# Value projection of the HGRN heads done for all four heads at once, with its buffers moved into the shared slot ring and the head stages reordered

A Trainium2 kernel in Tile, reviewed for correctness before it was run.

## The reference

~~~python
import math
import jax, jax.numpy as jnp
from jax import lax
import numpy as np
D_MODEL = 1024
BATCH = 1
SEQ = 2048
DEPTH = 1
MIX_WIDTH = D_MODEL
HG_HEADS = 4
HG_DK = 128
HG_DV = 128
HG_KEY_WIDTH = HG_HEADS * HG_DK
HG_VAL_WIDTH = HG_HEADS * HG_DV
HG_CHUNK = 64
ATT_HEADS = 8
ATT_KV_HEADS = 2
ATT_GROUP = ATT_HEADS // ATT_KV_HEADS
ATT_HD = 64
ATT_Q_WIDTH = ATT_HEADS * ATT_HD
ATT_KV_WIDTH = ATT_KV_HEADS * ATT_HD
WINDOW = 128
ATT_BLOCK = 128
HG_COLS = 2 * HG_KEY_WIDTH + 2 * HG_VAL_WIDTH
ATT_COLS = ATT_Q_WIDTH + 2 * ATT_KV_WIDTH
IN_COLS = HG_COLS + ATT_COLS
D_FF = 2816
CONV_W = 3
EPS = 1e-6
kernel_name = "hymba_hgrn2_swa_sink_convffn"
def rmsnorm(x, w, eps=EPS):
    xf = x.astype(jnp.float32)
    inv = lax.rsqrt(jnp.mean(xf * xf, axis=-1, keepdims=True) + eps)
    return (xf * inv * w.astype(jnp.float32)).astype(x.dtype)
def hgrn2_chunkwise(q, k, v, log_f):
    B, S, H, DK = q.shape
    DV = v.shape[-1]
    n = S // HG_CHUNK
    def to_chunks(a):
        return a.astype(jnp.float32).reshape(B, n, HG_CHUNK, H, a.shape[-1]).transpose(1, 0, 3, 2, 4)
    qc, kc, vc, gc = to_chunks(q), to_chunks(k), to_chunks(v), to_chunks(log_f)
    causal = jnp.tril(jnp.ones((HG_CHUNK, HG_CHUNK), dtype=bool))[:, :, None]
    def step(state, inp):
        qi, ki, vi, gi = inp
        b = jnp.cumsum(gi, axis=2)
        rel = b[:, :, :, None, :] - b[:, :, None, :, :]
        decay = jnp.exp(jnp.where(causal, rel, -jnp.inf))
        scores = jnp.einsum('bhtk,bhsk,bhtsk->bhts', qi, ki, decay)
        intra = jnp.einsum('bhts,bhsv->bhtv', scores, vi)
        inter = jnp.einsum('bhtk,bhkv->bhtv', qi * jnp.exp(b), state)
        b_last = b[:, :, -1:, :]
        new_state = state * jnp.exp(b_last)[:, :, 0, :, None] + jnp.einsum(
            'bhsk,bhsv->bhkv', ki * jnp.exp(b_last - b), vi)
        return new_state, intra + inter
    state0 = jnp.zeros((B, H, DK, DV), jnp.float32)
    _, out = lax.scan(step, state0, (qc, kc, vc, gc))
    return out.transpose(1, 0, 3, 2, 4).reshape(B, S, H, DV)
def sliding_window_attention_with_sinks(q, k, v, sinks):
    B, S = q.shape[0], q.shape[1]
    nb = S // ATT_BLOCK
    scale = 1.0 / math.sqrt(ATT_HD)
    qb = q.astype(jnp.float32).reshape(B, nb, ATT_BLOCK, ATT_KV_HEADS, ATT_GROUP, ATT_HD)
    def band_keys(a):
        ap = jnp.pad(a.astype(jnp.float32), ((0, 0), (ATT_BLOCK, 0), (0, 0), (0, 0)))
        ap = ap.reshape(B, nb + 1, ATT_BLOCK, ATT_KV_HEADS, ATT_HD)
        return jnp.concatenate([ap[:, :-1], ap[:, 1:]], axis=2)
    kb, vb = band_keys(k), band_keys(v)
    scores = jnp.einsum('bnqhgd,bnkhd->bnhgqk', qb, kb) * scale
    qi = jnp.arange(ATT_BLOCK)[:, None]
    kj = jnp.arange(2 * ATT_BLOCK)[None, :]
    dist = qi + ATT_BLOCK - kj
    band = (dist >= 0) & (dist < WINDOW)
    key_pos = jnp.arange(nb)[:, None] * ATT_BLOCK + jnp.arange(2 * ATT_BLOCK)[None, :] - ATT_BLOCK
    mask = band[None] & (key_pos >= 0)[:, None, :]
    scores = jnp.where(mask[None, :, None, None], scores, -jnp.inf)
    sink = sinks.astype(jnp.float32).reshape(ATT_KV_HEADS, ATT_GROUP)[None, None, :, :, None, None]
    m = jnp.maximum(jnp.max(scores, axis=-1, keepdims=True), sink)
    p = jnp.exp(scores - m)
    denom = jnp.sum(p, axis=-1, keepdims=True) + jnp.exp(sink - m)
    out = jnp.einsum('bnhgqk,bnkhd->bnqhgd', p / denom, vb)
    return out.reshape(B, S, ATT_HEADS * ATT_HD)
def causal_depthwise_conv(a, w, b):
    C = a.shape[-1]
    y = lax.conv_general_dilated(
        a, w[:, None, :].astype(a.dtype), window_strides=(1,), padding=[(CONV_W - 1, 0)],
        dimension_numbers=('NWC', 'WIO', 'NWC'), feature_group_count=C)
    return y + b.astype(a.dtype)
def setup_inputs(seed: int = 0) -> dict:
    key = jax.random.key(seed)
    ks = jax.random.split(key, 16)
    f32 = jnp.float32
    nrm = lambda k, shape, s: jax.random.normal(k, shape, f32) * s
    return {
        "x": jax.random.normal(ks[0], (BATCH, SEQ, D_MODEL), f32),
        "norm_mix_w": 1.0 + nrm(ks[1], (DEPTH, D_MODEL), 0.02),
        "w_in": nrm(ks[2], (DEPTH, D_MODEL, IN_COLS), D_MODEL ** -0.5),
        "b_attn": nrm(ks[3], (DEPTH, ATT_COLS), 0.02),
        "lb_logits": nrm(ks[4], (DEPTH + 1, HG_KEY_WIDTH), 0.1),
        "hg_norm_w": 1.0 + nrm(ks[5], (DEPTH, HG_DV), 0.02),
        "sinks": nrm(ks[6], (DEPTH, ATT_HEADS), 0.5),
        "w_out": nrm(ks[7], (DEPTH, MIX_WIDTH, D_MODEL), MIX_WIDTH ** -0.5),
        "norm_ffn_w": 1.0 + nrm(ks[8], (DEPTH, D_MODEL), 0.02),
        "w_gate": nrm(ks[9], (DEPTH, D_MODEL, D_FF), D_MODEL ** -0.5),
        "w_up": nrm(ks[10], (DEPTH, D_MODEL, D_FF), D_MODEL ** -0.5),
        "conv_w": nrm(ks[11], (DEPTH, CONV_W, D_FF), CONV_W ** -0.5),
        "conv_b": nrm(ks[12], (DEPTH, D_FF), 0.02),
        "w_down": nrm(ks[13], (DEPTH, D_FF, D_MODEL), D_FF ** -0.5),
        "final_norm_w": 1.0 + nrm(ks[14], (D_MODEL,), 0.02),
    }
def reference(x, norm_mix_w, w_in, b_attn, lb_logits, hg_norm_w, sinks, w_out,
              norm_ffn_w, w_gate, w_up, conv_w, conv_b, w_down, final_norm_w):
    B, S, _ = x.shape
    lb_all = jnp.cumsum(jax.nn.softmax(lb_logits.astype(jnp.float32), axis=0), axis=0)[:DEPTH]
    h = x
    for l in range(DEPTH):
        u = rmsnorm(h, norm_mix_w[l])
        proj = u @ w_in[l]
        hq, hf, hi, hg, att = jnp.split(
            proj, [HG_KEY_WIDTH, 2 * HG_KEY_WIDTH, 2 * HG_KEY_WIDTH + HG_VAL_WIDTH, HG_COLS], axis=-1)
        lb = lb_all[l]
        f = lb + (1.0 - lb) * jax.nn.sigmoid(hf.astype(jnp.float32))
        log_f = jnp.log(f).reshape(B, S, HG_HEADS, HG_DK)
        k_hg = (1.0 - f).reshape(B, S, HG_HEADS, HG_DK)
        q_hg = hq.astype(jnp.float32).reshape(B, S, HG_HEADS, HG_DK) * (HG_DK ** -0.5)
        v_hg = hi.reshape(B, S, HG_HEADS, HG_DV)
        o_hg = hgrn2_chunkwise(q_hg, k_hg, v_hg, log_f)
        o_hg = rmsnorm(o_hg, hg_norm_w[l]).reshape(B, S, HG_VAL_WIDTH)
        o_hg = (o_hg * jax.nn.silu(hg.astype(jnp.float32))).astype(h.dtype)
        att = att + b_attn[l]
        aq, ak, av = jnp.split(att, [ATT_Q_WIDTH, ATT_Q_WIDTH + ATT_KV_WIDTH], axis=-1)
        o_att = sliding_window_attention_with_sinks(
            aq.reshape(B, S, ATT_HEADS, ATT_HD),
            ak.reshape(B, S, ATT_KV_HEADS, ATT_HD),
            av.reshape(B, S, ATT_KV_HEADS, ATT_HD),
            sinks[l]).astype(h.dtype)
        mix = jnp.concatenate([o_hg, o_att], axis=-1)
        h = h + mix @ w_out[l]
        v = rmsnorm(h, norm_ffn_w[l])
        gate = causal_depthwise_conv(v @ w_gate[l], conv_w[l], conv_b[l])
        h = h + (jax.nn.silu(gate) * (v @ w_up[l])) @ w_down[l]
    return rmsnorm(h, final_norm_w)
_drawn_inputs = setup_inputs
def setup_inputs(seed=0):
    import zlib
    import numpy as np
    out = dict(_drawn_inputs(seed))
    spreads = {}
    factors = {'norm_mix_w': 2.805,
     'b_attn': 12.252,
     'hg_norm_w': 5.616,
     'sinks': 64.0,
     'norm_ffn_w': 4.266,
     'conv_b': 5.941,
     'final_norm_w': 23.56}
    for name, (base, spread) in spreads.items():
        noise = np.random.default_rng([zlib.crc32(name.encode()), seed]).standard_normal(out[name].shape)
        drawn = base * np.exp(spread * noise) if base else spread * noise
        out[name] = __import__('jax').numpy.asarray(drawn.astype(out[name].dtype))
    for name, factor in factors.items():
        out[name] = (out[name] * factor).astype(out[name].dtype)
    return out
~~~

## The kernel before

This version passed the check below.

Parts that the change does not touch are left out, as marked.

~~~python
import math
from contextlib import ExitStack
import concourse.bass as bass
import concourse.tile as tile
from concourse import mybir
from concourse._compat import with_exitstack
F32 = mybir.dt.float32
F32R = mybir.dt.float32r
U32 = mybir.dt.uint32
I32 = mybir.dt.int32
AF = mybir.ActivationFunctionType
ALU = mybir.AluOpType
AX = mybir.AxisListType
PSUM = bass.MemoryType.PSUM
P = 128
D = 1024
KT = D // P
S = 2048
HALF = 1024
NH = S // HALF
TT = HALF // P
NB = HALF // 512
HG = 4
ATT_J = 4
HD = 64
FF = 2816
FT = FF // P
EPS = 1e-6
PIECES = [2, 2, 2, 2, 2, 1]
OPS = ["B11", "T1", "B21", "T2", "T3", "B22", "T4"]
QUADS = ["A11", "A12", "A21", "A22"]
PRODUCTS = [("P1", "A11", "B11"), ("P5", "S1", "T1"), ("P6", "S2", "T2"), ("P3", "S4", "B22"),
            ("P7", "S3", "T3"), ("P2", "A12", "B21"), ("P4", "A22", "T4")]
AFTER = {2: 'po'}
LEVELS = [1, 2, 4, 8, 16, 32, 64]
NEG = -1.0e30
UT = 7
RAW = 3
VB = 2
@with_exitstack
def hymba_layer(ctx: ExitStack, tc: tile.TileContext, a: dict, out: bass.AP):
    nc = tc.nc
    def pool(name, bufs=1, space=None, stack=ctx, **kw):
        if space is not None:
            kw["space"] = space
        return stack.enter_context(tc.tile_pool(name=name, bufs=bufs, **kw))
    cp = pool("const")
    xp = pool("x")
    wp = pool("w")
    hp = pool("h")
    sp = pool("small", bufs=2)
    dp = pool("dram", space=bass.MemoryType.DRAM)
    mmp = pool("mm", bufs=4, space=PSUM)
    hgp = pool("hgp", bufs=2, space=PSUM)
    atp = pool("atp", bufs=2, space=PSUM)
    spaces = {"mm": mmp, "hg": hgp, "at": atp}
    def ps(kind, name):
        return spaces[kind].tile([P, 512], F32, tag=kind, name=name)
    aux = ("hg", "at")
    def halves():
        return [(b, slice(b * 512, (b + 1) * 512)) for b in range(NB)]
    nmw = cp.tile([P, KT], F32, name="nmw")
    nc.scalar.dma_start(nmw, a["norm_mix_w"])
    ones = cp.tile([P, P], F32, name="ones")
    nc.vector.memset(ones, 1.0)
    warm = cp.tile([P, 1], F32, name="warm")
    nc.scalar.activation(warm, ones[:, 0:1], AF.Sigmoid)
    ident = cp.tile([P, P], F32, name="ident")
# ... lines 69 to 71 left out
    state = cp.tile([P, HG, P], F32, name="state")
    nc.vector.memset(state, 0.0)
    halo = cp.tile([P, FT, 2], F32, name="halo")
    nc.vector.memset(halo, 0.0)
    kc = cp.tile([P, 2, P], F32R, name="kcarry")
    vc = cp.tile([P, P], F32, name="vcarry")
# ... lines 78 to 80 left out
    def constants():
        C.own = cp.tile([P, P], F32, name="own")
        C.ownT = cp.tile([P, P], F32, name="ownT")
        C.prevT = cp.tile([P, P], F32, name="prevT")
# ... lines 85 to 89 left out
        for m in LEVELS[:5]:
            t = cp.tile([P, 2, 64], F32, name=f"lmask{m}")
# ... lines 92 to 100 left out
        battn = C.battn = cp.tile([P, 6], F32, name="battn")
        nc.scalar.dma_start(battn, a["b_attn"])
        C.bq = cp.tile([P, ATT_J], F32, name="bq")
        nc.vector.tensor_scalar(C.bq, battn[:, 0:ATT_J], 0.125, None, op0=ALU.mult)
        C.hgw = cp.tile([P, 1], F32, name="hgw")
        nc.scalar.dma_start(C.hgw, a["hg_norm_w"])
        C.sinkb = cp.tile([P, ATT_J, 2], F32, name="sinkb")
        nc.scalar.dma_start(C.sinkb.rearrange("p j k -> p (j k)"), a["sinks"].to_broadcast([P, 8]))
        C.nfw = cp.tile([P, KT], F32, name="nfw")
        nc.scalar.dma_start(C.nfw, a["norm_ffn_w"])
        C.fnw = cp.tile([P, KT], F32, name="fnw")
        nc.scalar.dma_start(C.fnw, a["final_norm_w"])
        C.cw = cp.tile([P, FT, 4], F32, name="cw")
        nc.scalar.dma_start(C.cw, a["conv"])
        lbl = cp.tile([P, 2, HG], F32, name="lbl")
        nc.scalar.dma_start(lbl, a["lb_logits"])
        lbm = cp.tile([P, HG], F32, name="lbm")
        nc.vector.tensor_tensor(lbm, lbl[:, 0], lbl[:, 1], op=ALU.max)
        lbe = cp.tile([P, 2, HG], F32, name="lbe")
        nc.vector.tensor_tensor(lbe, lbl, lbm.unsqueeze(1).to_broadcast([P, 2, HG]), op=ALU.subtract)
        nc.scalar.activation(lbe, lbe, AF.Exp)
        nc.vector.tensor_tensor(lbm, lbe[:, 0], lbe[:, 1], op=ALU.add)
        nc.vector.reciprocal(lbm, lbm)
        C.lb = cp.tile([P, HG], F32, name="lb")
        nc.vector.tensor_tensor(C.lb, lbe[:, 0], lbm, op=ALU.mult)
        C.omlb = cp.tile([P, HG], F32, name="omlb")
        nc.vector.tensor_scalar(C.omlb, C.lb, -1.0, 1.0, op0=ALU.mult, op1=ALU.add)
    made = []
    def rsqrt(ss, n, scale, keep=None):
        ms = sp.tile([P, n], F32, tag=f"ms{n}", name="ms")
        nc.vector.tensor_scalar(ms, ss, scale, EPS, op0=ALU.mult, op1=ALU.add)
        y = sp.tile([P, n], F32, tag=f"y{n}{keep}", name="y")
        yi = y.bitcast(I32)
# ... lines 134 to 136 left out
        t = sp.tile([P, n], F32, tag=f"t{n}", name="t")
# ... lines 138 to 140 left out
            made.append(nc.vector.scalar_tensor_tensor(y, t, 1.5, y, op0=ALU.add, op1=ALU.mult))
        return y
    def raw4(src):
        t = wp.tile([P, D], F32, tag="raw", name="raw", bufs=RAW)
        if src is not None:
            nc.sync.dma_start(t, src)
        return t
    def prep(src, slots=False, parts=(slice(0, D),)):
        raw = raw4(None)
        hi, lo = [hp.tile([P, D], F32R, tag="m", name=f"w{t}", bufs=KT) if slots else
                  wp.tile([P, D], F32R, tag=t, name=f"w{t}", bufs=2) for t in ("hi", "lo")]
        for c in parts:
            nc.sync.dma_start(raw[:, c], src[:, c])
            nc.scalar.copy(hi[:, c], raw[:, c])
            nc.vector.tensor_tensor(lo[:, c], raw[:, c], hi[:, c].bitcast(F32), op=ALU.subtract)
        return hi, lo
    def unit(src, X, name, order=range(KT), kind="mm", then={}, in_turn=False):
        hi, lo = src if isinstance(src, tuple) else prep(src)
        o = [ps(aux[b] if kind == "aux" else kind, f"{name}{b}") for b in range(NB)]
        order = list(order)
        for both in [[h] for h in halves()] if in_turn else [halves()]:
            for i, kt in enumerate(order):
                if i in then:
                    then[i]()
                wh, wl = hi[:, kt * P:(kt + 1) * P], lo[:, kt * P:(kt + 1) * P]
                xh, xl = X[kt]
                for w, x, f, l in ((wh, xh, kt == order[0], False), (wh, xl, False, False),
                                   (wl, xh, False, kt == order[-1])):
                    for b, bs in both:
                        nc.tensor.matmul(o[b], w, x[:, bs], start=f, stop=l)
        return o
    def new_x():
        return (xp.tile([P, HALF], F32R, tag="xh", name="XH", bufs=KT),
                xp.tile([P, HALF], F32R, tag="xl", name="XL", bufs=KT))
    def split(src, w=None, eng=None, dst=None):
# ... lines 176 to 179 left out
        else:
            nc.scalar.activation(h, src, AF.Identity, scale=w)
            nc.vector.scalar_tensor_tensor(l, src, w, h.bitcast(F32), op0=ALU.mult, op1=ALU.subtract)
        return h, l
    class Stats:
        def __init__(self, acc, sq=None, eng=None, k=0):
            self.acc, self.sq, self.eng, self.k = acc, sq, eng or [nc.vector], k
        def halves(self):
            n = self.acc.shape[-1] // 2
            return [Stats(self.acc[:, i * n:(i + 1) * n], self.sq, self.eng, self.k) for i in range(2)]
        def add(self, src):
            t = self.acc if self.k == 0 else self.sq()[:, 0:src.shape[-1]] if self.sq else src
            nc.scalar.activation(t, src, AF.Square)
            if self.k:
                self.eng[self.k % len(self.eng)].tensor_tensor(self.acc, self.acc, t, op=ALU.add)
            self.k += 1
        def inverse(self, keep):
            n = self.acc.shape[-1]
            nt = n // P
            st = ps("hg", "pst")
            for c in range(nt):
                nc.tensor.matmul(st[:, c:c + 1], self.acc[:, c * P:(c + 1) * P], ones[:, 0:1],
                                 start=True, stop=True)
            self.rs = rsqrt(st[:, 0:nt], nt, 1.0 / D, keep)
            return made[-1]
        def spread(self, bank=None):
            n = self.acc.shape[-1]
            w = min(n, 512)
            for b in range(n // w):
                pb = ps(aux[b % 2 if bank is None else bank], "pinv")[:, 0:w]
                for c in range(w // P):
                    i = b * w // P + c
                    nc.tensor.transpose(pb[:, c * P:(c + 1) * P], self.rs[:, i:i + 1].to_broadcast([P, P]), ident)
                if bank is not None:
                    return pb
                nc.scalar.copy(self.acc[:, b * w:(b + 1) * w], pb)
    def inv_tile():
        return xp.tile([P, HALF], F32, tag="inv", name="invb", bufs=1)
    def slot(name):
        return hp.tile([P, HALF], F32, tag="m", name=name, bufs=KT)
    def load(hf, X, stage, W=None):
        st = Stats(inv_tile())
        for kt in range(KT):
            first = W is not None and kt == 0
            if W is not None and kt < 2:
                W.append(prep(a["w_att"][ATT_J + kt], parts=(slice(0, P), slice(P, D)) if first else (slice(0, D),)))
            x = stage()
            X.append(new_x())
            for c in [bs for _, bs in halves()] if first else [slice(0, HALF)]:
                nc.sync.dma_start(x[:, c], a["xP"][kt, :, hf * HALF + c.start:hf * HALF + c.stop])
                split(x[:, c], nmw[:, kt:kt + 1], dst=[t[:, c] for t in X[kt]])
            st.add(x)
            yield st
    def first_unit(X, W, i, then={}):
        return unit(W[i] if W else a["w_att"][ATT_J + i], X, "kv", then=then)
    def blocks(t, turn=False):
        v = t.rearrange("p (g r) -> p g r", r=32)
        return v[:, :, ::-1] if turn else v
    def across(t, base, dims):
        v = t[:, :]
        return bass.AP(v.tensor, v.offset + base, [list(v.ap[0])] + dims)
    def rows(kv):
        return slice(kv * HD, (kv + 1) * HD)
    def att_keys(hf, kv, invb, p):
        KS = p.tile([P, 2, P + HALF], F32R, name="KS")
        V = p.tile([P, 1 + TT, P], F32, name="V")
# ... lines 246 to 248 left out
        kT, vT = [p.tile([P, HALF], F32, tag="f", name=n, bufs=2) for n in ("kT", "vT")]
        for jj, dst in ((ATT_J, kT), (ATT_J + 1, vT)):
            o = kv[jj - ATT_J]
            for b, bs in halves():
                nc.vector.tensor_tensor(blocks(dst[:, bs], b), blocks(o[b]), blocks(invb[:, bs]), op=ALU.mult)
                nc.scalar.activation(dst[:, bs], dst[:, bs], AF.Identity, bias=C.battn[:, jj:jj + 1])
        for kv in range(2):
            r, other = rows(kv), rows(1 - kv)
            nc.scalar.copy(KS[r, kv, P:], kT[r])
            nc.vector.tensor_tensor(KS[other, kv, P:], kT[r], KS[r, kv, P:].bitcast(F32), op=ALU.subtract)
        for b in range(NB):
            pv = ps("at", "pv")
            for i in range(4):
                t0 = (b * 4 + i) * P
                nc.tensor.transpose(pv[:, i * P:(i + 1) * P], vT[:, t0:t0 + P], ident)
            nc.scalar.copy(V[:, 1 + 4 * b:5 + 4 * b].rearrange("p a b -> p (a b)"), pv)
        if hf + 1 < NH:
            nc.vector.tensor_copy(kc, KS[:, :, HALF:HALF + P])
            nc.vector.tensor_copy(vc, V[:, TT])
        return KS, V
    def attend(hf, j, X, invb, KS, V, mix, p):
        o = unit(a["w_att"][j], X, "q")
        qT = slot(f"att{j}")
        for b, bs in halves():
            nc.vector.scalar_tensor_tensor(blocks(qT[:, bs], b), blocks(o[b]), 0.125, blocks(invb[:, bs]),
                                           op0=ALU.mult, op1=ALU.mult)
            nc.scalar.activation(qT[:, bs], qT[:, bs], AF.Identity, bias=C.bq[:, j:j + 1])
        yield
        scs = []
        for g in range(NB):
            sc = p.tile([P, 2, 4, P], F32, tag="sc", name="sc", bufs=2)
            gs = slice(g * 512, (g + 1) * 512)
            for kv in range(2):
                r, other = rows(kv), rows(1 - kv)
                qh, ql = [p.tile([P, 512], F32R, tag="pp", name=n, bufs=4) for n in ("qh", "ql")]
# ... lines 284 to 307 left out
            m = p.tile([P, 2, 4], F32, tag="mx", name="m", bufs=2)
# ... lines 309 to 312 left out
            es = p.tile([P, 2, 4], F32, tag="es", name="es", bufs=2)
            nc.vector.tensor_tensor(es, sk, m, op=ALU.subtract)
            nc.vector.tensor_scalar(m, m, -1.0, None, op0=ALU.mult)
            den = p.tile([P, 2, 4], F32, tag="den", name="den", bufs=2)
# ... lines 317 to 326 left out
        for g, sc in enumerate(scs):
            pm = []
            for kv in range(2):
                pm.append([p.tile([P, 4, P], F32, tag="pp", name=n, bufs=4) for n in ("po", "pp")])
                pt = ps("at", "ppt")
                for i in range(4):
                    nc.tensor.transpose(pt[:, i * P:(i + 1) * P], sc[:, kv, i], ident)
                ptv = pt.rearrange("p (i q) -> p i q", i=4)
                for dst, mk in zip(pm[kv], (C.ownT, C.prevT)):
                    nc.vector.tensor_tensor(dst, ptv, mk.unsqueeze(1).to_broadcast([P, 4, P]), op=ALU.mult)
            oT = ps("at", "poT")
            for i in range(4):
                n = g * 4 + i
                noprev = hf == 0 and n == 0
                for prev in range(1 if noprev else 2):
                    for kv in range(2):
                        r = rows(kv)
                        nc.tensor.matmul(oT[r, i * P:(i + 1) * P], V[:, n + 1 - prev, r], pm[kv][prev][:, i],
                                         start=prev == 0, stop=noprev or prev == 1)
            gs = slice(g * 512, (g + 1) * 512)
            if j < ATT_J - 1:
                nc.scalar.copy(qT[:, gs], oT)
# ... lines 349 to 356 left out
    def hgrn(hf, h, X, invb, vs, WG, mix, p, fu=None):
        fu = fu or unit(a["w_f"][h], X, "f")
        f = p.tile([P, HALF], F32, tag="f", name="f", bufs=2)
        for b, bs in halves():
            nc.vector.tensor_tensor(f[:, bs], fu[b], invb[:, bs], op=ALU.mult)
            nc.scalar.activation(f[:, bs], f[:, bs], AF.Sigmoid)
        qu = unit(a["w_q"][h], X, "hq")
        q = slot(f"hg{h}")
        for b, bs in halves():
            nc.vector.scalar_tensor_tensor(q[:, bs], qu[b], 128.0 ** -0.5, invb[:, bs], op0=ALU.mult, op1=ALU.mult)
        nc.vector.tensor_scalar(f, f, C.omlb[:, h:h + 1], C.lb[:, h:h + 1], op0=ALU.mult, op1=ALU.add)
        yield
        K = p.tile([P, HALF], F32, tag="K", name="K", bufs=2)
        nc.vector.tensor_scalar(K, f, -1.0, 1.0, op0=ALU.mult, op1=ALU.add)
        Q = p.tile([P, HALF], F32, tag="Q", name="Q", bufs=2)
        nc.vector.tensor_tensor(Q, q, f, op=ALU.mult)
        ST = p.tile([P, TT, P], F32, tag="t4", name="ST", bufs=2)
        for b in range(NB):
            pd = ps("hg", "pdiag")
            for i in range(4):
                c = slice((b * 4 + i) * P, (b * 4 + i + 1) * P)
                nc.tensor.matmul(pd[:, i * P:(i + 1) * P], K[:, c], q[:, c], start=True, stop=True)
            nc.vector.tensor_tensor(ST[:, 4 * b:4 * b + 4], pd.rearrange("p (i t) -> p i t", i=4),
                                    ident.unsqueeze(1).to_broadcast([P, 4, P]), op=ALU.mult)
        late = h in (2,)
        def gate():
            gu = unit(WG.get(h, a["w_g"][h]), X, "g")
            s = p.tile([P, HALF], F32, tag="f", name="sg", bufs=2)
            t = p.tile([P, HALF], F32, tag="f", name="ug", bufs=2) if late else q
# ... lines 386 to 391 left out
        F = f
        for m in LEVELS:
            nb = HALF // (2 * m)
            pl = ps("hg", "plev")
            if m < 32:
                n, nu = 64 // m, TT // 2
                far, near = [[512 - m, 2], [P, nu], [2 * m, n], [1, m]], [[512 + m, 2], [P, nu], [2 * m, n], [1, m]]
                G = p.tile([P, 512], F32, tag="G", name="G", bufs=2)
                nc.scalar.copy(across(G, 0, [[m, 2], [P, nu], [2 * m, n], [1, m]]), across(K, 0, near))
                for u in range(nu):
                    marks[m] = nc.tensor.matmul(across(pl, u * 64, [[256, 2], [1, 64]]), G[:, u * P:(u + 1) * P],
                                                across(Q, u * P + m, [far[0]] + far[2:]), start=True, stop=True)
                nf = P // m
# ... lines 405 to 409 left out
            else:
                Qv = Q.rearrange("p (b w m) -> p b w m", w=2, m=m)
                Kv = K.rearrange("p (b w m) -> p b w m", w=2, m=m)
                for c in range(TT):
                    for s0 in range(0, P, 2 * m):
                        nc.tensor.matmul(pl[s0:s0 + m, c * m:(c + 1) * m], K[:, c * P + s0:c * P + s0 + m],
                                         Q[:, c * P + s0 + m:c * P + s0 + 2 * m], start=True, stop=True)
                Fv = F.rearrange("p (b w) -> p b w", w=2)
# ... lines 418 to 420 left out
            Fn = p.tile([P, nb], F32, tag=f"F{m}", name=f"F{m}", bufs=1)
            nc.vector.tensor_tensor(Fn, Fv[:, :, 0], Fv[:, :, 1], op=ALU.mult)
            F = Fn
            if m < 32:
                mk = C.lmask[m].bitcast(U32).rearrange("p s t -> p (s t)")
                nc.vector.copy_predicated(across(ST.rearrange("p c t -> p (c t)"), m, far),
                                          across(mk, 0, [[64, 2], [0, nu], [m, n], [1, m]]),
                                          pl.rearrange("p (s u b m) -> p s u b m", s=2, u=nu, m=m))
                continue
            for s0 in range(0, P, 2 * m):
                nc.scalar.copy(ST[s0:s0 + m, :, s0 + m:s0 + 2 * m],
                               pl[s0:s0 + m, 0:TT * m].rearrange("p (c m) -> p c m", c=TT))
        yield
        if h == HG - 1:
            gate()
            yield
        v = vs[h]
        Kn = p.tile([P, TT, P], F32, tag="t4", name="Kn", bufs=2)
        for b in range(NB):
            pk = ps("hg", "pkn")
            for i in range(4):
                c = slice((b * 4 + i) * P, (b * 4 + i + 1) * P)
                nc.tensor.transpose(pk[:, i * P:(i + 1) * P], K[:, c], ident)
            nc.scalar.copy(Kn[:, 4 * b:4 * b + 4].rearrange("p a b -> p (a b)"), pk)
        SS = p.tile([P, TT, P], F32, tag="SS", name="SS", bufs=1)
        for b in range(NB):
            pu = ps("hg", "pu")
            for i in range(4):
                c = 4 * b + i
                marks["pu"] = nc.tensor.matmul(pu[:, i * P:(i + 1) * P], Kn[:, c], v[:, c], start=True, stop=True)
            for i in range(4):
                c = 4 * b + i
                prev = state[:, h] if c == 0 else SS[:, c - 1]
                nc.vector.scalar_tensor_tensor(SS[:, c], prev, F[:, c:c + 1], pu[:, i * P:(i + 1) * P],
                                               op0=ALU.mult, op1=ALU.add)
        yield
        g = q
        if not late and h < HG - 1:
            gate()
            yield
        on = p.tile([P, TT, P], F32, tag="t4", name="on", bufs=2)
        ss = p.tile([P, TT], F32, tag="ss", name="ss", bufs=2)
        po = [ps("hg", "po") for _ in range(NB)]
        for c in range(TT):
            cs = slice(c * P, (c + 1) * P)
            prev = state[:, h] if c == 0 else SS[:, c - 1]
            o = po[c // 4][:, c % 4 * P:(c % 4 + 1) * P]
            nc.tensor.matmul(o, ST[:, c], v[:, c], start=True, stop=False)
            marks["po"] = nc.tensor.matmul(o, Q[:, cs], prev, start=False, stop=True)
            nc.scalar.activation(on[:, c], o, AF.Square, accum_out=ss[:, c:c + 1])
        rs = rsqrt(ss, TT, 1.0 / P)
        if h == HG - 1:
            mix[h] = new_x()
        else:
            mix[h] = g
        for b, bs in halves():
            nc.vector.tensor_tensor(on[:, 4 * b:4 * b + 4], po[b].rearrange("p (i t) -> p i t", i=4),
                                    rs[:, 4 * b:4 * b + 4].unsqueeze(2).to_broadcast([P, 4, P]), op=ALU.mult)
        for b, bs in halves():
            pt = ps("hg", "pot")
            for i in range(4):
                nc.tensor.transpose(pt[:, i * P:(i + 1) * P], on[:, 4 * b + i], ident)
            if late:
                nc.scalar.activation(blocks(q[:, bs]), blocks(pt, b), AF.Identity, scale=C.hgw)
            else:
                nc.vector.scalar_tensor_tensor(blocks(g[:, bs]), blocks(pt, b), C.hgw, blocks(g[:, bs]),
                                               op0=ALU.mult, op1=ALU.mult)
            if h == HG - 1:
                hi, lo = mix[h]
                nc.scalar.copy(hi[:, bs], g[:, bs])
                nc.vector.tensor_tensor(lo[:, bs], g[:, bs], hi[:, bs].bitcast(F32), op=ALU.subtract)
        nc.vector.tensor_copy(state[:, h], SS[:, TT - 1])
        yield
        if late:
            gate()
            yield
    def project_v(hf, pr, X, rs, p):
        v = [p.tile([P, TT, P], F32, tag="v", name="v", bufs=VB) for _ in range(2)]
        parts = [prep(a["w_v"][pr, s]) for s in range(2)]
        for tt in range(TT):
            o = ps("mm", "pvv")
            t = slice(tt * P, (tt + 1) * P)
            for kt in range(KT):
                hi, lo = parts[kt // 4]
                xh, xl = X[kt]
                c = slice((kt % 4) * 256, (kt % 4 + 1) * 256)
                nc.tensor.matmul(o[:, 0:256], xh[:, t], hi[:, c], start=kt == 0, stop=False)
                nc.tensor.matmul(o[:, 0:256], xl[:, t], hi[:, c], start=False, stop=False)
                nc.tensor.matmul(o[:, 0:256], xh[:, t], lo[:, c], start=False, stop=kt == KT - 1)
            for i in range(2):
                nc.scalar.activation(v[i][:, tt], o[:, i * P:(i + 1) * P], AF.Identity, scale=rs[:, tt:tt + 1])
        return v
    def split_into(h, l, src, eng=None):
        nc.scalar.copy(h, src)
        (eng or nc.vector).tensor_tensor(l, src, h.bitcast(F32), op=ALU.subtract)
    class Operands:
        def __init__(self, p):
            self.p, self.t = p, {}
        def get(self, op, i):
            if (op, i // 2) not in self.t:
                if op in ("B11", "T1", "B21"):
                    pl, tags, n = self.p, ("xh2", "xl2"), 6
                else:
                    pl, tags, n = xp, ("xh", "xl"), KT
                self.t[op, i // 2] = [pl.tile([P, 2, 512], F32R, tag=t, name=op, bufs=n) for t in tags]
            h, l = self.t[op, i // 2]
            return h[:, i % 2], l[:, i % 2]
    def out_proj(hf, M, p):
        order = [0, 4, 1, 5, 2, 6, 7, 3]
        lo, hi = slice(0, 512), slice(512, HALF)
        acc = inv_tile()
        st = Stats(acc)
        sts = [Stats(acc[:, bs], lambda: p.tile([P, 512], F32, tag="ut", name="sq", bufs=UT)) for _, bs in halves()]
# ... lines 534 to 536 left out
        W = [prep(a["w_out"][d], d == 2) for d in range(3)]
        first = None
        for d in range(KT):
            t = slot(f"h{d}")
            nc.sync.dma_start(t, a["xT"][d, :, hf * HALF:(hf + 1) * HALF])
            if d == KT - 2:
                W += [prep(a["w_out"][k]) for k in (d, d + 1)]
                first = prep_pair(a["w_gate"][0], a["w_gate"][1],
                                  lambda n, shape=[P, D]: p.tile(shape, F32R, tag="dd" if n == "dd" else "ga", name=n,
                                                                 bufs=1 if n == "dd" else 2),
                                  lambda n: p.tile([P, 512], F32, tag="ut", name=n, bufs=UT))
            if d >= len(W):
                W.append(prep(a["w_out"][d]))
            with tc.issue_after(marks[AFTER[d]].ins) if d in AFTER else ExitStack():
                o = unit(W[d], M, "pop", order, "at" if d == 2 else "mm", in_turn=d == KT - 1)
            k = dp.tile([P, HALF], F32, name=f"keep{hf}{d}")
            kept.append(k)
            u = v[d - 4] if d >= 4 else None
            w = [t[:, bs] if d < KT - 1 else p.tile([P, 512], F32, tag="ut", name="v7", bufs=UT) for _, bs in halves()]
            for b, bs in halves():
                nc.vector.tensor_tensor(t[:, bs], t[:, bs], o[b], op=ALU.add)
                sts[b].add(t[:, bs])
                nc.sync.dma_start(k[:, bs], t[:, bs])
                nc.scalar.activation(w[b], t[:, bs], AF.Identity, scale=C.nfw[:, d:d + 1])
                if d >= 4 and b == 0:
                    split_into(*ops.get("B21", d - 4), w[0])
            v.append(t)
            if d < 4:
                split_into(*ops.get("B11", d), t[:, lo])
                t1 = p.tile([P, 512], F32, tag="ut", name="t1", bufs=UT)
# ... lines 567 to 574 left out
                split_into(*ops.get(op, i), w[op == "B22"] if base + i == KT - 1 else v[base + i][:, part])
        return kept, ops, st, first
    def prep_pair(src1, src2, home=None, ut=None):
        r1, r2 = raw4(src1), raw4(src2)
        lo, hi = slice(0, 512), slice(512, D)
        def ring():
            return (wp.tile([P, D], F32R, tag="hi", name="whi", bufs=2),
                    wp.tile([P, D], F32R, tag="lo", name="wlo", bufs=2))
        def m(name, shape=[P, D], dt=F32R):
            return hp.tile(shape, dt, tag="m", name=name, bufs=KT)
        A = None if home else ring()
        if A:
            split_into(*A, r1)
        if home:
            S1, S2, S4 = [ut(n) for n in ("S1", "S2", "S4")]
        else:
            S = m("S", [P, D], F32)
            S1, S2, S4 = S[:, lo], S[:, hi], r1[:, hi]
        B = Sh, Sl = [(home or m)(n) for n in ("Sh", "Sl")]
# ... lines 594 to 602 left out
        if not A:
            A = ring()
            split_into(*A, r1)
        R = ring()
# ... lines 607 to 612 left out
    def pair_unit(W, ops, p, evac, then={}, ahead=False):
        def prod(o, w, t, more=False):
            wh, wl = W[w]
            then.pop(w, lambda: None)()
            for i in range(4):
                xh, xl = ops.get(t, i)
                ws = slice(i * P, (i + 1) * P)
                nc.tensor.matmul(o, wh[:, ws], xh, start=i == 0 and not more, stop=False, skip_group_check=more)
                nc.tensor.matmul(o, wh[:, ws], xl, start=False, stop=False, skip_group_check=more)
                nc.tensor.matmul(o, wl[:, ws], xh, start=False, stop=i == 3, skip_group_check=more)
        def out(o, name):
            t = p.tile([P, 512], F32, tag="ut", name=name, bufs=UT)
            nc.scalar.copy(t, o)
            return t
        X = ps("mm", "X")
        prod(X, "A11", "B11")
        s1 = out(X, "s1")
        Y = ps("hg", "Y")
        if ahead:
            prod(Y, "S1", "T1")
        Z = ps("at", "Z")
# ... lines 634 to 647 left out
    def gate_up(hf, ops, hs, nxt, p):
        acts = {op: [dp.tile([P, n, 512], F32, name=f"act{hf}{op}{i}") for i, n in enumerate(PIECES)] for op in OPS}
# ... lines 650 to 652 left out
        for pr in range(FT // 2):
            f0 = 2 * pr
            W, nxt = nxt, None
            ga = [p.tile([P, 2 + HALF], F32, tag="ga", name="ga", bufs=2) for _ in range(2)]
# ... lines 657 to 692 left out
            W = nxt
# ... lines 694 to 711 left out
    def down(hf, kept, acts, p):
        lo, hi = slice(0, 512), slice(512, HALF)
        final = hf + 1 == NH
        NP = len(PIECES)
        todo = [(name, w, t, j) for name, w, t in PRODUCTS for j in range(NP)]
        S = {}
        def w_raw(q, j, home=(p, "xl2", 6)):
            pl, tag, n = home
            t = pl.tile([P, PIECES[j], 512], F32, tag=tag, name="wr", bufs=n)
            nc.sync.dma_start(t, a["w_down"][QUADS.index(q), :, 2 * j:2 * j + PIECES[j]])
            return t
        def w_op(w, j):
            if w == "S1":
                r1, r2 = w_raw("A21", j), w_raw("A22", j)
                t = S[j] = p.tile([P, PIECES[j], 512], F32, tag="xh2", name="S", bufs=6)
# ... lines 727 to 739 left out
        def prep_piece(k):
            name, w, op, j = todo[k]
            raw = wp.tile([P, PIECES[j], 512], F32, tag="raw", name="raw", bufs=RAW)
# ... lines 743 to 752 left out
            for t, (pl, tags, n) in zip((raw, src), homes):
                h, l = [pl.tile([P, PIECES[j], 512], F32R, tag=g, name=g + "d", bufs=n) for g in tags]
# ... lines 755 to 768 left out
        def done(st, d, bs):
            st.add(hh[d][:, bs])
            weigh(d, bs)
        def product(k, o, d, cols=slice(0, 512)):
            name, _, _, j = todo[k]
            (ah, al), (wh, wl) = ready[k]
# ... lines 775 to 786 left out
        for k, (name, _, _, j) in enumerate(todo):
            if k + 2 < len(todo):
                ready[k + 2] = prep_piece(k + 2)
            if j == 0:
# ... lines 791 to 796 left out
                if name == "P3":
                    acc = inv_tile() if final else wp.tile([P, HALF], F32, tag="raw", name="sums", bufs=RAW)
                    s1, s2 = [Stats(acc[:, bs], lambda: p.tile([P, 512], F32, tag="ut", name="fsq", bufs=UT))
                              for bs in (lo, hi)]
                if name == "P2" and not final:
                    stage = iter(("xh2", "xl2") * (KT // 2))
                    loading = load(hf + 1, X, lambda: p.tile([P, HALF], F32, tag=next(stage), name="x", bufs=6))
# ... lines 804 to 834 left out
        if final:
# ... lines 836 to 838 left out
            for i, st in enumerate(quarters):
                bs = slice(i * 256, (i + 1) * 256)
                for d in range(4):
                    for k in range(end, len(todo)):
# ... lines 843 to 856 left out
            for i, st in enumerate(quarters):
                inv = st.spread(i)
                with tc.issue_after(last):
                    finish(hf, hh, st, slice(i * 256, (i + 1) * 256), (nc.scalar, nc.sync)[i], inv)
            return None
        kv = [first_unit(X, None, 0, {3: lambda: s1.inverse("o"), 7: lambda: xs.inverse("x")})]
        kv.append(first_unit(X, None, 1, {2: lambda: (s1.spread(), finish(hf, hh, s1, lo, nc.sync)), 4: xs.spread}))
        f0 = unit(a["w_f"][0], X, "f", kind="aux")
        return X, kv, xs.acc, xs.rs, f0
    def finish(hf, hh, st, bs, eng, inv=None):
        for d in range(KT):
# ... lines 868 to 870 left out
    X, W = [], []
    for xs in load(0, X, lambda: slot("x"), W):
        pass
    kv = [first_unit(X, W, i) for i in range(2)]
    constants()
    xs.inverse("x")
    f0 = unit(a["w_f"][0], X, "f", kind="aux", then={4: xs.spread})
    nxt = X, kv, xs.acc, xs.rs, f0
    for hf in range(NH):
        X, kv, invb, rs, f0 = nxt
        with ExitStack() as st:
            p = pool(f"mix{hf}", stack=st, reuse_waits="tile")
            KS, V = att_keys(hf, kv, invb, p)
            mix = [None] * KT
            vs = []
            M, WG = {}, {}
            def head(h):
                return (hgrn(hf, h, X, invb, vs, WG, mix, p, f0 if h == 0 else None),
                        attend(hf, h, X, invb, KS, V, mix, p))
            def step(*gens):
                for g in gens:
                    next(g)
            for h in range(HG - 2):
                hg, at = head(h)
                step(hg, hg, at)
                if h % 2 == 0:
                    vs += project_v(hf, h // 2, X, rs, p)
                WG[h] = prep(a["w_g"][h])
                step(at, hg, hg, at, at, hg)
            (h2, a2), (h3, a3) = head(HG - 2), head(HG - 1)
            step(h2, h2, a2)
            vs += project_v(hf, 1, X, rs, p)
            step(a2, h2, h3, a2, h2, a2)
            step(a3, h3, a3, h2, h3)
            for kt in (0, 4, 1, 5, 2, 6):
                M[kt] = split(mix[kt])
            step(h3, a3, h3, a3)
            M[7], M[3] = mix[7], mix[3]
        with ExitStack() as st:
            p = pool(f"ffn{hf}", stack=st, reuse_waits="tile")
            kept, ops, hs, first = out_proj(hf, M, p)
            acts = gate_up(hf, ops, hs, first, p)
            nxt = down(hf, kept, acts, p)
def _layout(i):
    import numpy as np
    def cols(w, idx):
        t = w[:, idx].reshape(KT, P, len(idx))
        return t.transpose(1, 0, 2).reshape(P, -1)
    x = i["x"][0]
    w_in = i["w_in"][0]
    ar = np.arange
    att0 = 2048
    att = [np.concatenate([att0 + j * HD + ar(HD), att0 + (j + 4) * HD + ar(HD)]) for j in range(4)]
    att += [att0 + 512 + ar(P), att0 + 640 + ar(P)]
    b = i["b_attn"][0]
    rows = [ar(P) + h * P for h in range(4)]
    rows += [512 + np.concatenate([j * HD + ar(HD), (j + 4) * HD + ar(HD)]) for j in range(4)]
    w_out = i["w_out"][0][np.concatenate(rows)]
    w_v = np.stack([cols(w_in, 1024 + pr * 256 + ar(256)).reshape(P, 2, D).transpose(1, 0, 2) for pr in range(2)])
    conv = np.concatenate([i["conv_w"][0], i["conv_b"]], 0)
    d = {
        "xT": x.T.reshape(KT, P, S),
        "xP": x[np.where(ar(S) // 512 % 2, ar(S) ^ 31, ar(S))].T.reshape(KT, P, S),
        "norm_mix_w": i["norm_mix_w"][0].reshape(KT, P).T,
        "w_q": np.stack([cols(w_in, h * P + ar(P)) for h in range(4)]),
        "w_f": np.stack([cols(w_in, 512 + h * P + ar(P)) for h in range(4)]),
        "w_v": w_v,
        "w_g": np.stack([cols(w_in, 1536 + h * P + ar(P)) for h in range(4)]),
        "w_att": np.stack([cols(w_in, c) for c in att]),
        "b_attn": np.stack([b[c - att0] for c in att], 1),
        "lb_logits": i["lb_logits"].reshape(2, HG, P).transpose(2, 0, 1),
        "hg_norm_w": i["hg_norm_w"].reshape(P, 1),
        "sinks": i["sinks"].reshape(2, 4).T.reshape(1, 8),
        "w_out": np.stack([cols(w_out, t * P + ar(P)) for t in range(KT)]),
        "norm_ffn_w": i["norm_ffn_w"].reshape(KT, P).T,
        "final_norm_w": i["final_norm_w"].reshape(KT, P).T,
        "w_gate": np.stack([cols(i["w_gate"][0], t * P + ar(P)) for t in range(FT)]),
        "w_up": np.stack([cols(i["w_up"][0], t * P + ar(P)) for t in range(FT)]),
        "conv": conv.reshape(4, FT, P).transpose(2, 1, 0),
    }
    w = i["w_down"][0].reshape(FT // 2, 2, P, 2, 4, P)
    d["w_down"] = w.transpose(3, 1, 2, 0, 4, 5).reshape(4, P, FT // 2, 512)
    return {k: np.ascontiguousarray(v) for k, v in d.items()}
def kernel(**inputs):
    import numpy as np
    import concourse.bacc as bacc
    from concourse.bass_utils import run_bass_kernel_spmd
    arrays = {f"in_{k}": v for k, v in _layout({k: np.asarray(v) for k, v in inputs.items()}).items()}
    nc = bacc.Bacc("TRN2", target_bir_lowering=False, num_devices=1, dynamic_dma_scratch_size=2048)
    aps = {k[3:]: nc.dram_tensor(k, v.shape, mybir.dt.from_np(v.dtype), kind="ExternalInput").ap()
           for k, v in arrays.items()}
    out = nc.dram_tensor("out", (KT, P, S), F32, kind="ExternalOutput").ap()
    with tile.TileContext(nc, schedule_with_timeline_sim=True) as tc:
        hymba_layer(tc, aps, out)
    r = run_bass_kernel_spmd(nc, [arrays], core_ids=[0])
    return np.ascontiguousarray(r.results[0]["out"].reshape(D, S).T).reshape(1, S, D)
~~~

## The change

The change computes the HGRN value projection once per half, with 512 moving columns per matmul instead of two passes of 256, so the tensor engine issues fewer and fuller matmuls. The four value tiles and half of the split weights live in the shared `m` ring, which grows to `MS = 10`. Room is found by dropping the `v` ring and taking `K` to one buffer. The first two heads' HGRN and attention stages are interleaved around the projection, with a third `t4` buffer for the second head's `ST`.

~~~diff
--- before.py
+++ after.py
@@ -35,9 +35,9 @@
 LEVELS = [1, 2, 4, 8, 16, 32, 64]
 NEG = -1.0e30
 UT = 7
 RAW = 3
-VB = 2
+MS = 10
 @with_exitstack
 def hymba_layer(ctx: ExitStack, tc: tile.TileContext, a: dict, out: bass.AP):
     nc = tc.nc
     def pool(name, bufs=1, space=None, stack=ctx, **kw):
@@ -146,9 +146,9 @@
             nc.sync.dma_start(t, src)
         return t
     def prep(src, slots=False, parts=(slice(0, D),)):
         raw = raw4(None)
-        hi, lo = [hp.tile([P, D], F32R, tag="m", name=f"w{t}", bufs=KT) if slots else
+        hi, lo = [hp.tile([P, D], F32R, tag="m", name=f"w{t}", bufs=MS) if slots else
                   wp.tile([P, D], F32R, tag=t, name=f"w{t}", bufs=2) for t in ("hi", "lo")]
         for c in parts:
             nc.sync.dma_start(raw[:, c], src[:, c])
             nc.scalar.copy(hi[:, c], raw[:, c])
@@ -215,9 +215,9 @@
                 nc.scalar.copy(self.acc[:, b * w:(b + 1) * w], pb)
     def inv_tile():
         return xp.tile([P, HALF], F32, tag="inv", name="invb", bufs=1)
     def slot(name):
-        return hp.tile([P, HALF], F32, tag="m", name=name, bufs=KT)
+        return hp.tile([P, HALF], F32, tag="m", name=name, bufs=MS)
     def load(hf, X, stage, W=None):
         st = Stats(inv_tile())
         for kt in range(KT):
             first = W is not None and kt == 0
@@ -365,13 +365,13 @@
         for b, bs in halves():
             nc.vector.scalar_tensor_tensor(q[:, bs], qu[b], 128.0 ** -0.5, invb[:, bs], op0=ALU.mult, op1=ALU.mult)
         nc.vector.tensor_scalar(f, f, C.omlb[:, h:h + 1], C.lb[:, h:h + 1], op0=ALU.mult, op1=ALU.add)
         yield
-        K = p.tile([P, HALF], F32, tag="K", name="K", bufs=2)
+        K = p.tile([P, HALF], F32, tag="K", name="K", bufs=1)
         nc.vector.tensor_scalar(K, f, -1.0, 1.0, op0=ALU.mult, op1=ALU.add)
         Q = p.tile([P, HALF], F32, tag="Q", name="Q", bufs=2)
         nc.vector.tensor_tensor(Q, q, f, op=ALU.mult)
-        ST = p.tile([P, TT, P], F32, tag="t4", name="ST", bufs=2)
+        ST = p.tile([P, TT, P], F32, tag="t4", name="ST", bufs=3)
         for b in range(NB):
             pd = ps("hg", "pdiag")
             for i in range(4):
                 c = slice((b * 4 + i) * P, (b * 4 + i + 1) * P)
@@ -434,9 +434,9 @@
         if h == HG - 1:
             gate()
             yield
         v = vs[h]
-        Kn = p.tile([P, TT, P], F32, tag="t4", name="Kn", bufs=2)
+        Kn = p.tile([P, TT, P], F32, tag="t4", name="Kn", bufs=3)
         for b in range(NB):
             pk = ps("hg", "pkn")
             for i in range(4):
                 c = slice((b * 4 + i) * P, (b * 4 + i + 1) * P)
@@ -457,9 +457,9 @@
         g = q
         if not late and h < HG - 1:
             gate()
             yield
-        on = p.tile([P, TT, P], F32, tag="t4", name="on", bufs=2)
+        on = p.tile([P, TT, P], F32, tag="t4", name="on", bufs=3)
         ss = p.tile([P, TT], F32, tag="ss", name="ss", bufs=2)
         po = [ps("hg", "po") for _ in range(NB)]
         for c in range(TT):
             cs = slice(c * P, (c + 1) * P)
@@ -493,23 +493,23 @@
         yield
         if late:
             gate()
             yield
-    def project_v(hf, pr, X, rs, p):
-        v = [p.tile([P, TT, P], F32, tag="v", name="v", bufs=VB) for _ in range(2)]
-        parts = [prep(a["w_v"][pr, s]) for s in range(2)]
+    def project_v(X, rs):
+        v = [slot(f"v{h}").rearrange("p (c d) -> p c d", d=P) for h in range(HG)]
+        parts = [prep(a["w_v"][s], s % 2 == 1) for s in range(4)]
         for tt in range(TT):
             o = ps("mm", "pvv")
             t = slice(tt * P, (tt + 1) * P)
             for kt in range(KT):
-                hi, lo = parts[kt // 4]
+                hi, lo = parts[kt // 2]
                 xh, xl = X[kt]
-                c = slice((kt % 4) * 256, (kt % 4 + 1) * 256)
-                nc.tensor.matmul(o[:, 0:256], xh[:, t], hi[:, c], start=kt == 0, stop=False)
-                nc.tensor.matmul(o[:, 0:256], xl[:, t], hi[:, c], start=False, stop=False)
-                nc.tensor.matmul(o[:, 0:256], xh[:, t], lo[:, c], start=False, stop=kt == KT - 1)
-            for i in range(2):
-                nc.scalar.activation(v[i][:, tt], o[:, i * P:(i + 1) * P], AF.Identity, scale=rs[:, tt:tt + 1])
+                c = slice(kt % 2 * 512, (kt % 2 + 1) * 512)
+                nc.tensor.matmul(o, xh[:, t], hi[:, c], start=kt == 0, stop=False)
+                nc.tensor.matmul(o, xl[:, t], hi[:, c], start=False, stop=False)
+                nc.tensor.matmul(o, xh[:, t], lo[:, c], start=False, stop=kt == KT - 1)
+            for h in range(HG):
+                nc.scalar.activation(v[h][:, tt], o[:, h * P:(h + 1) * P], AF.Identity, scale=rs[:, tt:tt + 1])
         return v
     def split_into(h, l, src, eng=None):
         nc.scalar.copy(h, src)
         (eng or nc.vector).tensor_tensor(l, src, h.bitcast(F32), op=ALU.subtract)
@@ -580,9 +580,9 @@
         def ring():
             return (wp.tile([P, D], F32R, tag="hi", name="whi", bufs=2),
                     wp.tile([P, D], F32R, tag="lo", name="wlo", bufs=2))
         def m(name, shape=[P, D], dt=F32R):
-            return hp.tile(shape, dt, tag="m", name=name, bufs=KT)
+            return hp.tile(shape, dt, tag="m", name=name, bufs=MS)
         A = None if home else ring()
         if A:
             split_into(*A, r1)
         if home:
@@ -889,19 +889,15 @@
                         attend(hf, h, X, invb, KS, V, mix, p))
             def step(*gens):
                 for g in gens:
                     next(g)
-            for h in range(HG - 2):
-                hg, at = head(h)
-                step(hg, hg, at)
-                if h % 2 == 0:
-                    vs += project_v(hf, h // 2, X, rs, p)
-                WG[h] = prep(a["w_g"][h])
-                step(at, hg, hg, at, at, hg)
-            (h2, a2), (h3, a3) = head(HG - 2), head(HG - 1)
-            step(h2, h2, a2)
-            vs += project_v(hf, 1, X, rs, p)
-            step(a2, h2, h3, a2, h2, a2)
+            (h0, a0), (h1, a1), (h2, a2), (h3, a3) = [head(h) for h in range(HG)]
+            step(h0, h0, a0, h1, a0)
+            step(a1, h1)
+            vs += project_v(X, rs)
+            step(h0, h0, a0, a0, h0, a1)
+            step(h2, h1, h1, a1, a1, h1)
+            step(h2, a2, a2, h2, h3, a2, h2, a2)
             step(a3, h3, a3, h2, h3)
             for kt in (0, 4, 1, 5, 2, 6):
                 M[kt] = split(mix[kt])
             step(h3, a3, h3, a3)
@@ -925,9 +921,9 @@
     b = i["b_attn"][0]
     rows = [ar(P) + h * P for h in range(4)]
     rows += [512 + np.concatenate([j * HD + ar(HD), (j + 4) * HD + ar(HD)]) for j in range(4)]
     w_out = i["w_out"][0][np.concatenate(rows)]
-    w_v = np.stack([cols(w_in, 1024 + pr * 256 + ar(256)).reshape(P, 2, D).transpose(1, 0, 2) for pr in range(2)])
+    w_v = cols(w_in, 1024 + ar(512)).reshape(P, 4, D).transpose(1, 0, 2)
     conv = np.concatenate([i["conv_w"][0], i["conv_b"]], 0)
     d = {
         "xT": x.T.reshape(KT, P, S),
         "xP": x[np.where(ar(S) // 512 % 2, ar(S) ^ 31, ar(S))].T.reshape(KT, P, S),
~~~

## The check

The check is the build for the chip, then a run in the instruction-level simulator with its race detector on. The run must end, and the outputs must be finite and agree with the reference within bounds. The ways it can end:

A. it passes
B. a data race: two accesses to the same memory (SBUF, PSUM or DRAM) that nothing orders, a PSUM bank conflict among them
C. a semaphore race: a wait that different increments can meet, or an increment or clear that is not ordered with a wait and can change what the wait sees
D. deadlock or hang: instructions wait on each other for ever, whether the build finds the cycle, the simulator stops, or the run times out
E. NaN or inf turns up in an output or on the way
F. wrong values: finite, but they differ from the reference by more than the check allows
G. a read of memory that was never written or still holds another tile's data, or an access out of bounds
H. the build refuses the kernel: no space, an operand or instruction that the hardware rules do not allow, or a check of the builder such as low-precision accumulation
I. the chip stops the program with an error

## The review, before the run

**Generator counts.** `hgrn` yields five times for every head, and the old calls advanced each `attend` four times. The new steps give h0 2+3, h1 1+1+3, h2 1+3+1, h3 1+2+2, and four calls to each of a0 to a3. No generator runs dry. `vs +=` extends the list that the generators already hold, and h0's third stage comes after `project_v`. `WG` stays empty, so `WG.get` falls back to the DRAM weight. Safe.

**Layout and PSUM.** `cols(w_in, 1024 + ar(512))` is [128, 8·512]. Cut in four, it puts `kt` in part `kt // 2` at column `kt % 2 * 512`, which is what the matmuls read. The output is 512 fp32, exactly one bank; per the Trainium skill's PSUM page that is the limit for one matmul. There is one start and one stop per group. Numerics are the same three-term split. Safe.

**`K`, now `bufs=1`.** K0 is written in h0's second stage. Its last reader is h0's third stage, `nc.tensor.transpose(pk[:, i * P:(i + 1) * P], K[:, c], ident)`. The new order is `step(h0, h0, a0, h1, a0)`, `step(a1, h1)`, `project_v`, then `step(h0, ...)`. So h1's second stage, which writes K1, stands in the code before h0's third stage.
- K1 needs K0's only slot, which is free only after the `pkn` transposes.
- `pkn` is a tile of the two-buffer PSUM tag `hg`. Tiles of one tag are first written in code order, and h1's `pdiag` and `plev` tiles come before it.
- `pdiag` of h1 is `matmul(..., K[:, c], q[:, c])` on K1.

The cycle is K1 → K0's release → `pkn` → h1's `pdiag` → K1. The old schedule finished h0 before h1's second stage, and it had two `K` buffers.

**The `m` ring, `MS = 10`.** First writes in code order for this stretch:
- `hg0`, `att0`, `hg1`, `att1`: 4 tiles. The `hg` tiles become the gated output (`mix[h] = g`), and attention copies its output back into `qT`. All four stay live until the `M[kt] = split(mix[kt])` loop near the end.
- `prep(a["w_v"][s], s % 2 == 1)` for s = 1 and 3: hi and lo each, 4 tiles, read through token tile `tt = 7`.
- `v0` to `v3`: 4 tiles, first written at `tt = 0`.

That is 12 live tiles for 10 slots. `v0` and `v1` take the last two and `v2` waits. The weights are released only after `tt = 7`. The `mm` tag has four banks, and `pvv` of `tt = 0` cannot be released until `v2` and `v3` are written, so `tt = 4` never gets a bank. This is a second cycle, independent of `K`. Ten would suffice if only `hg0` and `att0` preceded the projection. Later on the ring fits: at `att3` it holds eight mix tiles plus `v3`.

**Other rings.** `t4` with 3 holds ST0, ST1 and Kn0, then on0 after Kn0; fine. `F64` has one buffer and is also held by h0, but no matmul of h1's levels reads it, so it only delays. `SS`, `Q` and `f` reuse in order. The `hi`/`lo` rings hold parts 0 and 2 during the projection, which is exactly two.

**Space.** The mix pool loses 4 KiB (`K`) and 8 KiB (`v`) and gains 4 KiB (`t4`); the `m` ring gains 8 KiB, so that phase is level. The ffn phase grows by 8 KiB. The visible tiles come to about 220 KiB against 224 less the 2 KiB scratch. Hidden tiles leave some doubt.

**Races and unwritten reads.** All accesses go through Tile tiles and every `v` column is written before it is read. Nothing new here.

The least trusted place is the single `K` buffer under the new step order, with the `m` count in `project_v` next. Both should be reported as a slot deadlock at build.

A 3%, B 1%, C 0.5%, D 87%, E 0.5%, F 1%, G 1%, H 5.5%, I 0.5%
Forecast: D

## The result

The version deadlocked.

~~~text
DeadlockException: Deadlock detected!
Tile K_1014 (needed by I-1015, InstTensorScalarPtr from kernel.py::370) is waiting for a slot of tag 'K' (without tag= or offset=, a tile's tag is its name) of pool 'mix0' (bufs=1); all of that tag's slots are held by K_535.
Tile F64_1125 (needed by I-1126, InstTensorTensor from kernel.py::422) is waiting for a slot of tag 'F64' (without tag= or offset=, a tile's tag is its name) of pool 'mix0' (bufs=1); all of that tag's slots are held by F64_646.
Tile raw_1887 (needed by I-1890, InstDMACopy from kernel.py::153) is waiting for a slot of tag 'raw' (without tag= or offset=, a tile's tag is its name) of pool 'w' (bufs=3); all of that tag's slots are held by raw_1420, raw_1734, raw_1795.
Tile whi_1421 (needed by I-1424, InstTensorCopy from kernel.py::154) is waiting for a slot of tag 'hi' of pool 'w' (bufs=2); all of that tag's slots are held by whi_1133, whi_1145.
Tile v2_1130 (needed by I-1183, InstActivation from kernel.py::511) is waiting for a slot of tag 'm' of pool 'h' (bufs=10); all of that tag's slots are held by att0_705, att1_1009, hg0_531, hg1_827, v0_1128, v1_1129, whi_1139, whi_1151, wlo_1140, wlo_1152.
Tile pvv_1272 (needed by I-1273, InstMatmult from kernel.py::507) is waiting for a slot of tag 'mm' of pool 'mm' (bufs=4); all of that tag's slots are held by pvv_1156, pvv_1185, pvv_1214, pvv_1243.
If the tiles on a line above must be live at the same time, raise bufs= for their tag or give some of them another tag.
  line 959, in kernel: with tile.TileContext(nc, schedule_with_timeline_sim=True) as tc:
~~~

## Why

Two changes, each under the new step order, close a wait cycle, and the message shows tiles waiting in both.

**The `m` ring.** From `hg0` on, code order in pool `h` up to the projection is `hg0`, `att0`, `hg1`, `att1`. These come from `step(h0, h0, a0, h1, a0)` and `step(a1, h1)`. Inside `project_v`, the weights of the odd parts are written next, by `prep(a["w_v"][s], s % 2 == 1)`: two `whi` and two `wlo`. Then `v0` to `v3` get their first write at `tt = 0`.

That makes 4 + 4 + 4 = 12 tiles live together, and `MS = 10`. The ten holders listed for `v2_1130` are exactly the first eight plus `v0` and `v1`.

- None of the ten can be released. The `hg` and `att` tiles carry mix rows until the `split(mix[kt])` loop. The weights are read through `tt = 7`. `v0` and `v1` have readers in later stages.
- One trip of `project_v` has 1 `pvv` tile, 24 matmuls and 4 activations, so 29 numbers. That is the spacing of `pvv_1156`, `1185`, `1214`, `1243` and `1272`. `I-1183` is therefore the third activation of `tt = 0`, the first write of `v2`. `pvv_1272` is `tt = 4`.
- The holders of tag `mm` are the banks of `tt = 0` to `3`. Each still has its read into `v2` outstanding, and `tt = 4` needs one of them. The weights wait for `tt = 7`, `tt = 4` waits for a bank, the banks wait for `v2`, and `v2` waits for a weight slot.

**The `K` tile.** In code order, `K_535` is written in h0's second stage. `K_1014` is written in h1's second stage, which is in `step(a1, h1)`. The last read of `K_535`, the `pkn` transposes in h0's third stage, comes after `project_v`.

With `bufs=1`, `K_1014` waits for those transposes. Their tile has tag `hg`, and h1's `pdiag` and `plev` tiles of that tag are earlier in code order, so they must be written first. `pdiag` reads `K_1014`. The cycle closes without the `m` ring.

**The remaining lines follow.** `F64_1125` waits for `F64_646`, which h0's `SS` step reads in its third stage. Nothing before that stage needs the new `F64`. `whi_1421` waits for parts 0 and 2 of `w_v`. `raw_1887` waits behind it, since `raw_1420` is the raw tile of that same `prep`.

The column order of the new `w_v` layout and the three `t4` buffers have no part in it. The 512-column matmuls matter only in that they need all four weight parts and all four value tiles at once.

**Repair.** No repair is shown. One that the evidence supports reorders the calls and adds no memory (not run):

~~~python
step(h0, h0, a0, a0)
vs += project_v(X, rs)
step(h0, h1, a1, h1)
step(h0, a0, a0, h0, a1)
~~~

The later steps stay as they are, and each generator keeps its number of calls. Only `hg0` and `att0` then precede the projection, giving 2 + 4 + 4 = 10 slots. h0's `pkn` stands before h1's `K`, so one `K` buffer is enough. By the code this removes both cycles at their cause. It gives up the work of h1 and a1 that stood before the projection, and the cost of that is not known.

Restoring `bufs=2` for `K` alone would leave the `m` cycle, and `MS = 12` alone would leave the `K` cycle (both not run).

Not settled: whether the version fits in SBUF with larger rings, whether a later stage or the second half would block too, and whether the values are right.

## On a chip

No program for the chip comes of this version: the exception is raised on leaving the `TileContext`, before `run_bass_kernel_spmd` is reached. In the order in which the code writes the tiles, the `m` ring needs twelve live tiles for ten slots, so waits emitted in that order could never be met. Both cycles rest on the rule that tiles of one tag are first written in code order: the `m` cycle because `hg1` and `att1` come before the weights, the `K` cycle because h1's `pdiag` comes before h0's `pkn`. This rests on the code and the tool message.

## The review in hindsight

The forecast and both causes were right. Two counts decided it. One placed h1's second stage before h0's third and followed the single `K` through `pkn` and `pdiag`. The other summed the `m` ring: "That is 12 live tiles for 10 slots. `v0` and `v1` take the last two and `v2` waits." The message lists those ten holders and the fifth `pvv` tile, as the review said.

The review also judged correctly that `F64` closes no cycle of its own. Its statement that the `hi`/`lo` rings hold "exactly two" parts explains the waiting `whi_1421`, though it did not go on to say that the next `prep` would queue behind them.

Its ranking put `K` first and the `m` count second. Nothing in the evidence ranks them, since each cycle is closed by itself. Its findings on layout and numerics were not tested by this run.

## What to carry to other kernels

When a producer is moved ahead of or between interleaved stages, list every tile of each shared tag in the order of first writes, mark the last reader of each, and compare the live count with `bufs` at the fullest point. When a ring shrinks to one buffer, check that the old tile's last reader stands before the new tile's first write in code, and that the reader needs no slot of another tag which the new tile's consumers take first. In a message with several waiting lines, look, with the code beside them, for the cycles that close by themselves: here there were two, one behind the `K` line and one behind the `v2` and `pvv` lines, and by the code the remaining waits only followed from them.
